# A change to a kernel

A Trainium2 kernel in Tile. Each change is traced through the code before it is run; then its result is given, and at the end why.

## The inputs

From the reference program:

~~~python
D_MODEL = 1024
BATCH = 1
SEQ = 2048
DEPTH = 1
CHUNK = 64
QBLOCK = 128
MIX_WIDTH = D_MODEL
DIFF_HEADS = 4
DIFF_DH = 64
DIFF_VD = 2 * DIFF_DH
FOX_HEADS = 8
FOX_DH = 64
ROPE_THETA = 500000.0
ROPE_DIM = DIFF_DH // 4
D_FF = ((8 * D_MODEL // 3 + 255) // 256) * 256
EPS = 1e-5
NEG = -1e30
DIFF_QK_W = DIFF_HEADS * 2 * DIFF_DH
DIFF_V_W = DIFF_HEADS * DIFF_VD
FOX_W = FOX_HEADS * FOX_DH
PROJ_W = 2 * DIFF_QK_W + DIFF_V_W + 3 * FOX_W + FOX_HEADS
SPLITS = (DIFF_QK_W,
          2 * DIFF_QK_W,
          2 * DIFF_QK_W + DIFF_V_W,
          2 * DIFF_QK_W + DIFF_V_W + FOX_W,
          2 * DIFF_QK_W + DIFF_V_W + 2 * FOX_W,
          2 * DIFF_QK_W + DIFF_V_W + 3 * FOX_W)
kernel_name = "hybrid_diffattn_forgetting_attn_block"
_drawn_inputs = setup_inputs
def setup_inputs(seed: int = 0) -> dict:
    key = jax.random.key(seed)
    ks = jax.random.split(key, 16)
    f32 = jnp.float32
    nrm = lambda k, shp, s: jax.random.normal(k, shp, f32) * s
    return {
        "x": jax.random.normal(ks[0], (BATCH, SEQ, D_MODEL), f32),
        "norm1_g": 1.0 + nrm(ks[1], (DEPTH, D_MODEL), 0.02),
        "w_in": nrm(ks[2], (DEPTH, D_MODEL, PROJ_W), D_MODEL ** -0.5),
        "b_f": 3.0 + nrm(ks[3], (DEPTH, FOX_HEADS), 0.5),
        "lam_q1": nrm(ks[4], (DEPTH, DIFF_DH), 0.1),
        "lam_k1": nrm(ks[5], (DEPTH, DIFF_DH), 0.1),
        "lam_q2": nrm(ks[6], (DEPTH, DIFF_DH), 0.1),
        "lam_k2": nrm(ks[7], (DEPTH, DIFF_DH), 0.1),
        "subln_g": 1.0 + nrm(ks[8], (DEPTH, DIFF_VD), 0.02),
        "w_out": nrm(ks[9], (DEPTH, MIX_WIDTH, D_MODEL), MIX_WIDTH ** -0.5),
        "norm2_g": 1.0 + nrm(ks[10], (DEPTH, D_MODEL), 0.02),
        "w_gate": nrm(ks[11], (DEPTH, D_MODEL, D_FF), D_MODEL ** -0.5),
        "w_up": nrm(ks[12], (DEPTH, D_MODEL, D_FF), D_MODEL ** -0.5),
        "w_down": nrm(ks[13], (DEPTH, D_FF, D_MODEL), D_FF ** -0.5),
        "normf_g": 1.0 + nrm(ks[14], (D_MODEL,), 0.02),
    }
def setup_inputs(seed=0):
    import zlib
    import numpy as np
    out = dict(_drawn_inputs(seed))
    spreads = {}
    factors = {'lam_k1': 3.37, 'lam_q2': 3.594, 'subln_g': 5.005, 'norm2_g': 4.461, 'normf_g': 2.875}
    for name, (base, spread) in spreads.items():
        noise = np.random.default_rng([zlib.crc32(name.encode()), seed]).standard_normal(out[name].shape)
        drawn = base * np.exp(spread * noise) if base else spread * noise
        out[name] = __import__('jax').numpy.asarray(drawn.astype(out[name].dtype))
    for name, factor in factors.items():
        out[name] = (out[name] * factor).astype(out[name].dtype)
    return out
~~~

## The kernel

This version passes the check below. Parts that the changes do not touch are left out, as marked.

~~~python
import math
from contextlib import ExitStack
from functools import partial
import numpy as np
import concourse.bass as bass
import concourse.tile as tile
from concourse import mybir
from concourse.masks import make_identity
from concourse._compat import with_exitstack
F32 = mybir.dt.float32
F32R = mybir.dt.float32r
BF16 = mybir.dt.bfloat16
AF = mybir.ActivationFunctionType
ALU = mybir.AluOpType
PSUM = bass.MemoryType.PSUM
P = 128
S = 2048
D = 1024
DK = D // P
NT = S // P
NCH = S // 512
DH = 64
VD = 128
NDIFF = 4
NFOX = 8
ROPE = 16
THETA = 500000.0
FF = 2816
NF = FF // P
PW = 3080
EPS = 1e-5
NEG = -1e30
# ... lines 33 to 39 stand in the diff
FIN_F = 3
FIN2_D = 3
SQ = 9
# ... lines 43 to 50 stand in the diff
LOOK_D = 3.25
OVER_F = 1.0
OVER_D = 0.5
LAM_INIT = 0.8 - 0.6 * math.exp(0.0)
O_DQ, O_DK, O_DV, O_FQ, O_FK, O_FV = 0, 512, 1024, 1536, 2048, 2560
@with_exitstack
def block_kernel(
    ctx: ExitStack,
    tc: tile.TileContext,
    x: bass.AP,
    norm1_g: bass.AP,
    w_e: bass.AP,
    w_t: bass.AP,
    b_f: bass.AP,
    lam_q1: bass.AP,
    lam_k1: bass.AP,
    lam_q2: bass.AP,
    lam_k2: bass.AP,
    subln_g: bass.AP,
    w_out: bass.AP,
    norm2_g: bass.AP,
    w_gate: bass.AP,
    w_up: bass.AP,
    w_down: bass.AP,
    normf_g: bass.AP,
    rope: bass.AP,
    out: bass.AP,
# ... lines 78 to 84 stand in the diff
    dram = ctx.enter_context(tc.tile_pool(name="dram", bufs=1, space=bass.MemoryType.DRAM))
    def f32(ap):
        return ap.bitcast(F32)
    ident = const.tile([P, P], F32, name="ident")
    make_identity(nc, ident)
    identb = const.tile([P, P], BF16, name="identb")
    nc.vector.tensor_copy(identb, ident)
    causal = const.tile([P, P], BF16, name="causal")
    nc.vector.memset(causal, 0.0)
    nc.gpsimd.affine_select(
        out=causal, in_=causal, pattern=[[-1, P]], base=0, channel_multiplier=1,
        compare_op=ALU.is_ge, fill=NEG,
    )
    chunked = const.tile([P, 64], BF16, name="chunked")
    nc.vector.memset(chunked, 0.0)
    nc.vector.memset(chunked[0:64, :], NEG)
    mhalf = const.tile([P, 8], F32, name="mhalf")
    nc.vector.memset(mhalf, -0.5)
    gcol = const.tile([P, 2, DK], F32, name="gcol")
    sublnb = const.tile([P, VD], F32, name="sublnb")
    neglam = const.tile([P, 1], F32, name="neglam")
    fq_d = [dram.tile([8, 2, DH, 2, 256], F32, name=f"fq_d{g}") for g in range(4)]
    fk_d = [dram.tile([2, P, S], F32, name=f"fk_d{g}") for g in range(4)]
    dq_d = dram.tile([8, 8, DH, 2, 256], F32, name="dq_d")
    dk_d = dram.tile([2, 8 * DH, S], F32, name="dk_d")
    dv_d = dram.tile([S, NDIFF, VD], F32, name="dv_d")
# ... lines 111 to 116 stand in the diff
    def split_psum(hi, lo, ps):
        nc.scalar.copy(hi, ps)
        nc.vector.tensor_sub(lo, ps, f32(hi))
    with ExitStack() as c1:
        raw = c1.enter_context(tc.tile_pool(name="rawA", bufs=3))
        hpool = c1.enter_context(tc.tile_pool(name="hT", bufs=1))
        wp = c1.enter_context(tc.tile_pool(name="wA", bufs=14))
        cA = c1.enter_context(tc.tile_pool(name="cA", bufs=1))
        psT = c1.enter_context(tc.tile_pool(name="psTA", bufs=2, space=PSUM))
        psM = c1.enter_context(tc.tile_pool(name="psMA", bufs=6, space=PSUM))
        def slot(shape, dt, name):
            return wp.tile(shape, dt, name=name, tag="w4k")
        hTh, hTl = [], []
        for c in range(NCH):
            hTh.append(hpool.tile([P, DK, 512], F32R, name=f"hTh{c}"))
            hTl.append(hpool.tile([P, DK, 512], F32R, name=f"hTl{c}"))
        def load_x(t):
            xt = slot([P, D], F32, "xt")
            nc.sync.dma_start(out=xt, in_=x[t * P:(t + 1) * P, :])
            return xt
        def norm(xt, on_act):
            ss = small.tile([P, 1], F32, name="ss")
            r = small.tile([P, 1], F32, name="rstd")
            if on_act:
                s2 = small.tile([P, 2], F32, name="s2")
                for h in range(2):
                    pj = psM.tile([P, 512], F32, name="psM")
                    nc.scalar.activation(pj, xt[:, h * 512:(h + 1) * 512], AF.Square, accum_out=s2[:, h:h + 1])
                nc.vector.tensor_add(ss, s2[:, 0:1], s2[:, 1:2])
                rstd_of(r, ss, 1)
                nc.scalar.activation(xt, xt, AF.Copy, scale=r)
            else:
                sq = slot([P, D], F32, "sq")
                nc.vector.tensor_tensor_reduce(sq, xt, xt, 1.0, 0.0, ALU.mult, ALU.add, ss)
                rstd_of(r, ss, 1)
                nc.vector.tensor_scalar(xt, xt, r, None, ALU.mult)
        def norm_two(rows):
            rs = []
            for xt in rows:
                ss = small.tile([P, 1], F32, name="ss")
                r = small.tile([P, 1], F32, name="rstd")
                s2 = small.tile([P, 2], F32, name="s2")
                pj = psM.tile([P, 512], F32, name="psM")
                nc.scalar.activation(pj, xt[:, 0:512], AF.Square, accum_out=s2[:, 0:1])
                sq = slot([P, 512], F32, "sqh")
                b = xt[:, 512:1024]
                nc.vector.tensor_tensor_reduce(sq, b, b, 1.0, 0.0, ALU.mult, ALU.add, s2[:, 1:2])
                nc.gpsimd.tensor_tensor(ss, s2[:, 0:1], s2[:, 1:2], ALU.add)
                rstd_of(r, ss, 1)
                rs.append(r)
            for xt, r in zip(rows, rs):
                nc.scalar.activation(xt[:, 0:512], xt[:, 0:512], AF.Copy, scale=r)
                nc.vector.tensor_scalar(xt[:, 512:1024], xt[:, 512:1024], r, None, ALU.mult)
        def turn(c, rows, k):
            ps = psT.tile([P, 512], F32, name="psT")
            for t4 in range(4):
                nc.tensor.transpose(ps[:, t4 * P:(t4 + 1) * P], rows[t4][:, k * P:(k + 1) * P], ident)
            nc.scalar.activation(hTh[c][:, k, :], ps, AF.Copy, scale=gcol[:, 0, k:k + 1])
            nc.vector.scalar_tensor_tensor(
                hTl[c][:, k, :], ps, gcol[:, 0, k:k + 1], f32(hTh[c][:, k, :]), ALU.mult, ALU.subtract)
        def turn_two(c, h, rows):
            hs = slice(h * 256, (h + 1) * 256)
            for k0 in range(0, DK, 2):
                ps = psT.tile([P, 512], F32, name="psT")
                for ki in range(2):
                    for i in range(2):
                        nc.tensor.transpose(ps[:, (2 * ki + i) * P:(2 * ki + i + 1) * P],
                                            rows[i][:, (k0 + ki) * P:(k0 + ki + 1) * P], ident)
                for ki in range(2):
                    k = k0 + ki
                    pv = ps[:, ki * 256:(ki + 1) * 256]
                    nc.scalar.activation(hTh[c][:, k, hs], pv, AF.Copy, scale=gcol[:, 0, k:k + 1])
                    nc.vector.scalar_tensor_tensor(
                        hTl[c][:, k, hs], pv, gcol[:, 0, k:k + 1], f32(hTh[c][:, k, hs]), ALU.mult, ALU.subtract)
        def raw_e(e):
            r = raw.tile([P, DK, P], F32, name="wraw", tag="wraw")
            nc.sync.dma_start(out=r, in_=w_e[e])
            return r
        def split_e(r):
            hi = slot([P, DK, P], F32R, "whi")
            lo = slot([P, DK, P], F32R, "wlo")
            nc.scalar.copy(hi, r)
            nc.vector.tensor_sub(lo, r, f32(hi))
            return hi, lo
        def load_e(e):
            return split_e(raw_e(e))
        def load_t(off, n):
            ws = []
            for k in range(DK):
                r = raw.tile([P, 520], F32, name="wraw2", tag="wraw")
                nc.sync.dma_start(out=r[:, 0:n], in_=w_t[k * P:(k + 1) * P, off:off + n])
                w = slot([P, 2, 520], F32R, "wt")
                nc.scalar.copy(w[:, 0, 0:n], r[:, 0:n])
                nc.vector.tensor_sub(w[:, 1, 0:n], r[:, 0:n], f32(w[:, 0, 0:n]))
                ws.append(w)
            return ws
        def mm3(ps, k, lh, ll, rh, rl):
            nc.tensor.matmul(ps, lh, rh, start=k == 0, stop=False)
            nc.tensor.matmul(ps, lh, rl, start=False, stop=False)
            nc.tensor.matmul(ps, ll, rh, start=False, stop=k == DK - 1)
        def e_major(w, c, ps=None, cs=slice(0, 512)):
            if ps is None:
                ps = psM.tile([P, 512], F32, name="psM")
            for k in range(DK):
                mm3(ps[:, cs], k, w[0][:, k, :], w[1][:, k, :], hTh[c][:, k, cs], hTl[c][:, k, cs])
            return ps
        def t_major(ws, t, lo, n):
            c, o = t // 4, (t % 4) * P
            ps = psM.tile([P, 512], F32, name="psM")
            for k in range(DK):
                mm3(ps[:, 0:n], k, hTh[c][:, k, o:o + P], hTl[c][:, k, o:o + P],
                    ws[k][:, 0, lo:lo + n], ws[k][:, 1, lo:lo + n])
# ... lines 229 to 244 left out
        rows = [load_x(0), load_x(1)]
# ... lines 246 to 248 left out
        ps = psM.tile([P, 512], F32, name="psM")
# ... lines 250 to 263 left out
        for c in range(NCH):
            nxt = [load_x(4 * c + 4 + i) for i in range(4)] if c + 1 < NCH else None
            for e in range(4):
# ... lines 267 to 275 left out
                hl = slot([P, 2, 512], F32R, "hl")
# ... lines 277 to 290 left out
        nxt = w4_
        for e in range(4):
            w = nxt
            if e < 3:
                nxt = load_e(5 + e)
            else:
                wt = load_t(0, 520)
            for c in range(NCH):
                ps = e_major(w, c)
                hl = slot([P, 2, 512], F32R, "hl")
# ... lines 301 to 316 left out
        nc.scalar.activation(es, es, AF.Exp, scale=-1.0)
# ... lines 318 to 320 left out
        def forget_sums():
# ... lines 322 to 324 left out
            for c in range(NCH):
                ps = psT.tile([P, 512], F32, name="psT")
                for t4 in range(4):
                    nc.tensor.transpose(ps[0:NFOX, t4 * P:(t4 + 1) * P], zs[:, c * 4 + t4, :], ident)
                cs = slot([NFOX, 512], F32, "cs")
# ... lines 330 to 342 left out
        nxt = load_e(10)
        for c in range(NCH):
# ... lines 345 to 360 left out
            for i in range(2):
                hl = slot([P, 2, 512], F32R, "hl")
# ... lines 363 to 365 left out
        for e in range(6):
            w = nxt
            if e < 5:
                nxt = load_e(11 + e)
            else:
                wt = load_t(520, 512)
            for c in range(NCH):
                ps = e_major(w, c)
                hl = slot([P, 2, 512], F32R, "hl")
                split_psum(hl[:, 0, :], hl[:, 1, :], ps)
                put = put_queries if e < 3 else put_comps
# ... lines 377 to 382 left out
    with ExitStack() as c2:
        def pool(name, bufs):
            return c2.enter_context(tc.tile_pool(name=name, bufs=bufs, reuse_waits="tile"))
        kp, qp, cp, sq, vp = pool("kp", 3), pool("qp", 3), pool("cp", 6), pool("sq", SQ), pool("vp", 3)
        sp, pt, ob, zp = pool("sp", SP), pool("pt", PT), pool("ob", 2), pool("zp", 1)
        psS = c2.enter_context(tc.tile_pool(name="psS", bufs=4, space=PSUM, reuse_waits="tile"))
        psP = c2.enter_context(tc.tile_pool(name="psP", bufs=3, space=PSUM, reuse_waits="tile"))
        psO = c2.enter_context(tc.tile_pool(name="psO", bufs=1, space=PSUM, reuse_waits="tile"))
# ... lines 391 to 401 left out
        def load_group(g, b, later=None):
            cols = slice(b * 1024, (b + 1) * 1024)
            ks = kp.tile([P, 2, 1024], F32R, name="ks")
            kh, kl = (dk_d[i][g * P:(g + 1) * P, cols] if g < NDIFF else fk_d[g - NDIFF][i][:, cols] for i in range(2))
# ... lines 406 to 410 left out
            rows = slice(b * 8, (b + 1) * 8)
# ... lines 412 to 426 left out
        def values_of(g, rows):
            if g >= NDIFF:
                h = (g - NDIFF) * 2
                v = vp.tile([P, 8, 256], F32R, name="v", tag="v")
                src = fv_d[:, h:h + 2].rearrange("(t p) h c d -> p t (h c d)", p=P)[:, rows]
# ... lines 432 to 436 left out
        def begin(g, j, n):
# ... lines 438 to 440 left out
            src = (dq_d[2 * g:2 * g + 2, j] if g < NDIFF else fq_d[g - NDIFF][j]).rearrange("m r h t -> r m (h t)")
# ... lines 442 to 446 left out
        def scores(u, s):
# ... lines 448 to 454 left out
            st = [None, None]
            for m in range(2):
                u.p[s, m] = [(lo, hi, (sq if m or u.n < FIRST else sp).tile([P, 1024], F32, name="p_sb")) for lo, hi in halves]
            for a, cw in chunks:
                pss = [psS.tile([P, 512], F32, name="psS") for _ in range(2)]
                mw = max(cw, 256)
                ks, _, cks = u.kv[a // 1024]
                cols = slice(a % 1024, a % 1024 + mw)
                last = a + cw == w
# ... lines 464 to 471 left out
                for m in range(2):
                    lo, hi, pt_ = [e for e in u.p[s, m] if e[0] <= a < e[1]][0]
                    ov = pt_[:, a - lo:a - lo + cw]
                    if fox:
                        mx = small.tile([P, 1], F32, name="mx", bufs=8)
# ... lines 477 to 480 left out
                    else:
                        mx = small.tile([P, 1], F32, name="mx", bufs=8)
# ... lines 483 to 490 left out
            def expo(m, i):
                lo, hi, pt_ = u.p[s, m][i]
                pv = pt_[:, 0:hi - lo]
                acc = u.l[:, 1 - s, m:m + 1] if nh == 1 else lp[:, i, m:m + 1]
# ... lines 495 to 509 left out
        def p_of(u, s, m, kt):
            a = kt * P
            lo, hi, t = [e for e in u.p[s, m] if e[0] <= a < e[1]][0]
# ... lines 513 to 525 left out
        def values(u):
# ... lines 527 to 531 left out
            def pv(m, kt, i, th):
                st, sp_ = count[0] == 0, count[0] == total - 1
# ... lines 534 to 555 left out
            def end(osb):
                mo = ob.tile([P, 2, VD], F32, name="mo")
                po = psP.tile([P, 2, 2, P], F32, name="po", tag="psP")
# ... lines 559 to 569 left out
                else:
                    for s in range(2):
                        nc.tensor.transpose(po[:, 1 - s, 0, :], osb[:, 0, s * P:(s + 1) * P], ident)
                    ss = small.tile([P, 2], F32, name="oss")
                    le = small.tile([P, 2], F32, name="ole")
                    for s in range(2):
                        nc.scalar.activation(mo[:, s, :], po[:, s, 0, :], AF.Square, accum_out=ss[:, s:s + 1])
                    nc.gpsimd.tensor_tensor(le, u.l[:, :, 0], u.l[:, :, 0], ALU.mult)
                    nc.gpsimd.tensor_scalar(le, le, EPS, 0.0, ALU.mult, ALU.add)
                    nc.gpsimd.tensor_scalar(ss, ss, 1.0 / VD, 0.0, ALU.mult, ALU.add)
                    nc.gpsimd.tensor_tensor(ss, ss, le, ALU.add)
                    nc.gpsimd.tensor_tensor(ss, ss, mhalf[:, 0:2], ALU.pow)
                    late.append((clock[0] + FIN2_D, u.n, 1, partial(scaled, mo, po, ss)))
                    return
                store(mo)
            def scaled(mo, po, ss):
                for s in range(2):
                    nc.scalar.activation(mo[:, s, :], po[:, s, 0, :], AF.Copy, scale=ss[:, s:s + 1])
                nc.gpsimd.tensor_tensor(mo, mo, sublnb.unsqueeze(1).broadcast_to([P, 2, VD]), ALU.mult)
                store(mo)
            def store(mo):
                c0 = u.g * VD if u.g < NDIFF else NDIFF * VD + (u.g - NDIFF) * VD
                rows = mix_d[2 * u.j * P:(2 * u.j + 2) * P, c0:c0 + VD].rearrange("(b p) c -> p b c", p=P)
                nc.gpsimd.dma_start(out=rows, in_=mo)
            step = 0
            for k0 in range(0, nk, 2):
                for m in range(nm):
                    ps = psP.tile([P, 512], F32, name="ps", tag="psP")
                    lastg = k0 == nk - 2
                    for i in range(2):
                        for s in range(2):
                            if lastg and i == 1 and s == 1:
                                continue
                            nc.tensor.transpose(
                                ps[:, (2 * i + s) * P:(2 * i + s + 1) * P],
                                p_of(u, s, m, k0 + i), ident)
# ... lines 606 to 612 left out
                    if fox:
                        hi = th[:, 0].rearrange("p a b -> p (a b)")[:, 0:n]
                        lo = th[:, 1].rearrange("p a b -> p (a b)")[:, 0:n]
                    step += 1
                    clock[0] += 1
                    if fox and not lastg and step % POOL_EVERY == 1:
                        pf = ob.tile([P, 512], F32, name="pf")
                        nc.scalar.copy(pf, ps)
                        nc.gpsimd.tensor_scalar(hi, pf, 1.0, 0.0, ALU.mult, ALU.add)
                        nc.gpsimd.tensor_sub(lo, pf, f32(hi))
                        lag = POOL_LAG
                    elif fox:
                        split_psum(hi, lo, ps[:, 0:n])
                        lag = PV_LAG
                    else:
                        nc.scalar.copy(th.rearrange("p a b -> p (a b)")[:, 0:n], ps[:, 0:n])
                        lag = PV_LAG_D
                    late.append((clock[0] + lag, u.n, 0, partial(pair, m, k0, th)))
                    run_late(clock[0])
                    yield
        order = [4, 5, 6, 7, 0, 1, 2, 3]
        units = [(g, j) for g in order for j in range(8)]
        waiting = []
        loaded = {order[0]: [load_group(order[0], 0, waiting)]}
        made = [begin(*units[n], n) for n in range(3)]
        loaded[order[0]].append(load_group(order[0], 1, waiting))
# ... lines 639 to 643 left out
        def score_stream():
            for i in range(2 * len(units)):
                g, j = units[i // 2]
                if i % 2 == 0:
                    while len(made) < min(i // 2 + 2, len(units)):
                        g_, j_ = units[len(made)]
                        made.append(begin(g_, j_, len(made)))
                    if i // 2 % 8 == LOAD_AT and order.index(g) + 1 < len(order):
                        nxt = order[order.index(g) + 1]
                        loaded[nxt] = [load_group(nxt, 0)]
                    if i // 2 % 8 == HALF_AT and g != order[0]:
                        loaded[g].append(load_group(g, 1))
# ... lines 656 to 661 left out
                for k, _ in enumerate(steps):
# ... lines 663 to 666 left out
                    yield i + (k + 1) / n
            while todo:
                todo.pop(0)()
            yield 2.0 * len(units) + 4
        stream = score_stream()
        at = [0.0]
        def advance(to):
            while at[0] < min(to, 2.0 * len(units) + 4):
                at[0] = next(stream)
        for i, (g, j) in enumerate(units):
            base = 2 * i + (LOOK_F if g >= NDIFF else LOOK_D)
            advance(base)
            n = (j + 1) * (2 if g >= NDIFF else 1)
            for k, _ in enumerate(values(made[i])):
                advance(base + 2.0 * (k + 1) / n)
            made[i] = None
        while late:
            run_late(1 << 20)
# ... lines 685 to 886 stand in the diff
    w = np.asarray(w_in)[0]
    qk = w[:, O_DQ:O_DV].reshape(D, 16, DH)
    cols = [w[:, O_FQ:O_FK], w[:, O_FK:O_FV], qk[:, :, 0:8].reshape(D, P), qk[:, :, 8:16].reshape(D, P)]
    for m in (0, 8):
        for d in (16, 32, 48):
            cols.append(qk[:, m:m + 8, d:d + 16].reshape(D, P))
# ... lines 893 to 898 stand in the diff
    return np.stack([np.cos(ang), np.sin(ang)]).astype(np.float32)
def kernel(**inputs):
    import concourse.bacc as _bacc
    from concourse.bass_utils import run_bass_kernel_spmd as _run
    nc = _bacc.Bacc("TRN2", target_bir_lowering=False, num_devices=1)
# ... lines 904 to 909 stand in the diff
        args.append(nc.dram_tensor(f"in_{name}_dram", a.shape, mybir.dt.from_np(a.dtype), kind="ExternalInput").ap())
    args.append(nc.dram_tensor("out_0_dram", (1, S, D), F32, kind="ExternalOutput").ap())
    with tile.TileContext(nc) as tc:
        block_kernel(tc, *args)
    r = _run(nc, [arrays], core_ids=[0])
    return r.results[0]["out_0_dram"]
~~~

## The check

Each version is built for the chip and then run in the instruction-level simulator with its race detector on. The run must end, and the outputs must be finite and agree with the reference within bounds. A version can fail by a data race, a semaphore race, a deadlock, NaN or inf, wrong values, a read of memory that it has not written, or a refusal by the build. The simulator fills memory that was never written with NaN and refuses most reads of bytes that still belong to an earlier tile. Tile gives a tile its slot at its first write; tiles of one tag take their slots in the order in which the code first writes them, while other ready work may be reordered; a deadlock over slots is found when the kernel is built. The race detector takes semaphore waits and drains, with what follows from them, as order. Queue order serves between TensorE's matmuls and transposes, except in the row-tile case below; on another engine it does not order a compute instruction's write after an earlier compute instruction's read, whatever the distance. It also counts as data races, when nothing orders them, two engines on one PSUM bank and 32-partition quadrant, reads included; two matmuls from different row tiles of one tiling mode into one bank and quadrant; and two Pool instructions in which different Q7 cores both read or both write the same 16 partitions, the cores being counted from each operand's start partition. A wait on an engine's compute instruction covers its earlier compute instructions. Most reads of SBUF or PSUM bytes last written under another tensor's name are refused, padding included.

## Change 1, to the kernel above

~~~diff
--- before.py
+++ after.py
@@ -33,7 +33,6 @@
 POOL_EVERY = 5
 POOL_LAG = 5
 HALF_AT = 2
-HALVES = (0, 1)
 LOAD_AT = 4
 PV_LAG = 3
 PV_LAG_D = 2
@@ -43,8 +42,6 @@
 FIRST = 2
 SP = 9
 PT = 5
-MIX_AHEAD = 2
-GU_AT = 0
 TURNS = ((), (), (0, 1, 2, 3), (4, 5, 6, 7))
 FIN_D = 1
 LOOK_F = 3.25
@@ -78,7 +75,7 @@
 ):
     nc = tc.nc
     x, w_out = x[0], w_out[0]
-    w_gate, w_up, w_down = w_gate[0], w_up[0], w_down[0]
+    w_down = w_down[0]
     out = out[0]
     const = ctx.enter_context(tc.tile_pool(name="const", bufs=1))
     small = ctx.enter_context(tc.tile_pool(name="small", bufs=4))
@@ -111,6 +108,10 @@
     fv_d = dram.tile([S, NFOX, 2, DH], F32, name="fv_d")
     ck_d = dram.tile([NFOX, S], F32, name="ck_d")
     mix_d = dram.tile([S, D], F32, name="mix_d")
+    x1_d = dram.tile([S, D], F32, name="x1_d")
+    h2_d = dram.tile([NCH, 2, 2, P, 4, 256], F32, name="h2_d")
+    a_d = dram.tile([2, 7, NF // 4 + 1, P, 2, 512], F32, name="a_d")
+    wd_d = dram.tile([7, NF // 4 + 1, P, 2, 512], F32, name="wd_d")
     def rstd_of(dst, ss, n, eps=EPS, mean=1.0 / D):
         nc.gpsimd.tensor_scalar(dst, ss, mean, eps, ALU.mult, ALU.add)
         nc.gpsimd.tensor_tensor(dst, dst, mhalf[:, 0:n], ALU.pow)
@@ -685,202 +686,339 @@
     with ExitStack() as c3:
         def pool(name, bufs):
             return c3.enter_context(tc.tile_pool(name=name, bufs=bufs, reuse_waits="tile"))
-        rawC, hp0, w4, hp1 = pool("rawC", 4), pool("hp0", 1), pool("w4", 20), pool("hp1", 1)
-        x1p, afp = pool("x1p", 9), pool("afp", 2)
-        psT = c3.enter_context(tc.tile_pool(name="psTC", bufs=2, space=PSUM, reuse_waits="tile"))
-        psM = c3.enter_context(tc.tile_pool(name="psMC", bufs=6, space=PSUM, reuse_waits="tile"))
-        def slot(shape, dt, name):
-            return w4.tile(shape, dt, name=name, tag="w4")
-        def load_w(src, shape):
-            r = rawC.tile(shape, F32, name="rawc", tag="rawc")
-            nc.sync.dma_start(out=r, in_=src)
-            hi = slot(shape, F32R, "whi")
-            lo = slot(shape, F32R, "wlo")
-            nc.scalar.copy(hi, r)
-            nc.vector.tensor_sub(lo, r, f32(hi))
-            return hi, lo
-        def prep_wo(n):
-            return [load_w(w_out[k * P:(k + 2) * P, n * 512:(n + 1) * 512].rearrange("(k p) c -> p k c", p=P),
-                           [P, 2, 512]) for k in range(0, DK, 2)]
-        def new_mix():
-            return [(p.tile([P, DK, 512], F32R, name="mh", tag="h2h"),
-                     p.tile([P, DK, 512], F32R, name="ml", tag="h2l")) for p in (hp0, hp1)]
-        def prep_mix(half, t8, mT):
-            mh, ml = mT[t8 // 4]
-            t = half * 8 + t8
-            mx = rawC.tile([P, DK, P], F32, name="mx", tag="rawc")
+        mp, xp, rawO, wop, hp = pool("mT", 3), pool("xO", 3), pool("rawO", 4), pool("wO", 1), pool("hO", 4)
+        psT = c3.enter_context(tc.tile_pool(name="psTO", bufs=3, space=PSUM, reuse_waits="tile"))
+        psM = c3.enter_context(tc.tile_pool(name="psMO", bufs=5, space=PSUM, reuse_waits="tile"))
+        mixT, wo = {}, {}
+        def prep_mix(t):
+            if t % 4 == 0:
+                mixT[t // 4] = (mp.tile([P, DK, 512], F32R, name="mh", tag="mh"),
+                                mp.tile([P, DK, 512], F32R, name="ml", tag="ml"))
+            mh, ml = mixT[t // 4]
+            mx = rawO.tile([P, DK, P], F32, name="mx", tag="rawO")
             nc.sync.dma_start(out=mx.rearrange("p k c -> p (k c)"), in_=mix_d[t * P:(t + 1) * P, :])
-            tt = slice(t8 % 4 * P, (t8 % 4 + 1) * P)
+            tt = slice(t % 4 * P, (t % 4 + 1) * P)
             for q in range(2):
                 qs = slice(q * 4, q * 4 + 4)
                 ps = psT.tile([P, 512], F32, name="psT")
                 for k in range(4):
                     nc.tensor.transpose(ps[:, k * P:(k + 1) * P], mx[:, q * 4 + k, :], ident)
                 split_psum(mh[:, qs, tt], ml[:, qs, tt], ps.rearrange("p (a b) -> p a b", b=P))
-        def load_gu(fg):
-            fs = slice(fg * P, (fg + 2) * P)
-            wg, wu = [], []
-            for kk in range(2):
-                rows_ = slice(kk * 512, (kk + 1) * 512)
-                wg.append(load_w(w_gate[rows_, fs].rearrange("(k p) f -> p k f", p=P), [P, 4, 256]))
-                wu.append(load_w(w_up[rows_, fs].rearrange("(k p) f -> p k f", p=P), [P, 4, 256]))
-            return wg, wu
-        mT = new_mix()
-        for t8 in range(MIX_AHEAD):
-            prep_mix(HALVES[0], t8, mT)
-        wo = prep_wo(0)
-        for half in HALVES:
-            x1 = []
-            h2h, h2l = [], []
-            def out_proj(t8, n):
-                mh, ml = mT[t8 // 4]
-                tt = slice(t8 % 4 * P, (t8 % 4 + 1) * P)
-                if n == 0:
-                    xt = x1p.tile([P, D], F32, name="x1")
-                    x1.append(xt)
-                    t = half * 8 + t8
-                    nc.sync.dma_start(out=xt, in_=x[t * P:(t + 1) * P, :])
-                ps = psM.tile([P, 512], F32, name="psM")
-                for k in range(DK):
-                    wh, wl = wo[k // 2][0][:, k % 2, :], wo[k // 2][1][:, k % 2, :]
-                    nc.tensor.matmul(ps, mh[:, k, tt], wh, start=k == 0, stop=False)
-                    nc.tensor.matmul(ps, mh[:, k, tt], wl, start=False, stop=False)
-                    nc.tensor.matmul(ps, ml[:, k, tt], wh, start=False, stop=k == DK - 1)
-                xs = x1[t8][:, n * 512:(n + 1) * 512]
-                nc.vector.tensor_add(xs, ps, xs)
-            def turn_h2(t2):
-                hh, hl = h2h[t2 // 2], h2l[t2 // 2]
-                cols = slice(t2 % 2 * 256, (t2 % 2 + 1) * 256)
-                rows = []
-                for i in range(2):
-                    xt = x1[t2 * 2 + i]
-                    hn = slot([P, D], F32, "hn")
-                    ss = small.tile([P, 1], F32, name="ss")
-                    nc.scalar.activation(hn, xt, AF.Square, accum_out=ss)
-                    r = small.tile([P, 1], F32, name="rstd")
-                    rstd_of(r, ss, 1)
-                    nc.scalar.activation(hn, xt, AF.Copy, scale=r)
-                    rows.append(hn)
-                for k0 in range(0, DK, 2):
+        def prep_wo(n, k):
+            r = rawO.tile([P, 2, 512], F32, name="wor", tag="rawO")
+            nc.sync.dma_start(out=r, in_=w_out[k * P:(k + 2) * P, n * 512:(n + 1) * 512].rearrange(
+                "(k p) c -> p k c", p=P))
+            hi = wop.tile([P, 2, 512], F32R, name=f"woh{n}{k}")
+            lo = wop.tile([P, 2, 512], F32R, name=f"wol{n}{k}")
+            nc.scalar.copy(hi, r)
+            nc.vector.tensor_sub(lo, r, f32(hi))
+            wo[n, k] = (hi, lo)
+        rows = {}
+        def out_proj(t, n):
+            mh, ml = mixT[t // 4]
+            tt = slice(t % 4 * P, (t % 4 + 1) * P)
+            if n == 0:
+                rows[t] = xp.tile([P, D], F32, name="x1")
+                nc.sync.dma_start(out=rows[t], in_=x[t * P:(t + 1) * P, :])
+            ps = psM.tile([P, 512], F32, name="psM")
+            for k in range(DK):
+                wh, wl = (w[:, k % 2, :] for w in wo[n, k // 2 * 2])
+                nc.tensor.matmul(ps, mh[:, k, tt], wh, start=k == 0, stop=False)
+                nc.tensor.matmul(ps, mh[:, k, tt], wl, start=False, stop=False)
+                nc.tensor.matmul(ps, ml[:, k, tt], wh, start=False, stop=k == DK - 1)
+            xs = rows[t][:, n * 512:(n + 1) * 512]
+            nc.vector.tensor_add(xs, ps, xs)
+        def second_norm(t):
+            xt = rows[t]
+            nc.gpsimd.dma_start(out=x1_d[t * P:(t + 1) * P, :], in_=xt)
+            hn = hp.tile([P, D], F32, name="hn", tag="hO")
+            ss = small.tile([P, 1], F32, name="ss")
+            nc.scalar.activation(hn, xt, AF.Square, accum_out=ss)
+            r = small.tile([P, 1], F32, name="rstd")
+            rstd_of(r, ss, 1)
+            nc.scalar.activation(hn, xt, AF.Copy, scale=r)
+            rows[t] = hn
+        def turn_h2(t2):
+            for kh in range(2):
+                b = hp.tile([P, 4, 256], F32, name="h2b", tag="hO")
+                for k0 in range(0, 4, 2):
                     ps = psT.tile([P, 512], F32, name="psT")
                     for ki in range(2):
                         for i in range(2):
+                            k = kh * 4 + k0 + ki
                             nc.tensor.transpose(ps[:, (2 * ki + i) * P:(2 * ki + i + 1) * P],
-                                                rows[i][:, (k0 + ki) * P:(k0 + ki + 1) * P], ident)
+                                                rows[2 * t2 + i][:, k * P:(k + 1) * P], ident)
                     for ki in range(2):
-                        k = k0 + ki
+                        k = kh * 4 + k0 + ki
                         pv = ps[:, ki * 256:(ki + 1) * 256]
-                        oh = hh[:, k, cols]
-                        nc.scalar.activation(oh, pv, AF.Copy, scale=gcol[:, 1, k:k + 1])
-                        nc.vector.scalar_tensor_tensor(hl[:, k, cols], pv, gcol[:, 1, k:k + 1], f32(oh),
-                                                       ALU.mult, ALU.subtract)
-            for t8 in range(8):
-                out_proj(t8, 0)
-                if t8 + MIX_AHEAD < 8:
-                    prep_mix(half, t8 + MIX_AHEAD, mT)
-                if t8 == 4:
-                    wo1 = prep_wo(1)
-            wo = wo1
-            for t8 in range(8):
-                out_proj(t8, 1)
-                if t8 == GU_AT:
-                    nxt = load_gu(0)
-                if t8 % 4 == 3:
-                    p = hp0 if t8 == 3 else hp1
-                    h2h.append(p.tile([P, DK, 512], F32R, name="h2h", tag="h2h"))
-                    h2l.append(p.tile([P, DK, 512], F32R, name="h2l", tag="h2l"))
-                    turn_h2(t8 // 2 - 1)
-                if t8 % 4 == 3:
-                    turn_h2(t8 // 2)
-            def keep(ins):
-                return tc.keep_in_program_order(ins) if final else ins
-            def square_sum(t8, n0, n1, ss):
-                xs = x1[t8][:, n0:n1]
-                sq = slot([P, D], F32, "fsq")
-                sn = small.tile([P, 1], F32, name="ss")
-                keep(nc.vector.tensor_tensor_reduce(sq[:, n0:n1], xs, xs, 1.0, 0.0 if ss is None else ss,
-                                                    ALU.mult, ALU.add, sn))
-                return sn
-            def finish(t8, o, r):
-                t = half * 8 + t8
-                keep(nc.vector.scalar_tensor_tensor(o, x1[t8], r, normfb, ALU.mult, ALU.mult))
-                nc.sync.dma_start(out=out[t * P:(t + 1) * P, :], in_=o)
-            def finish_last(t8, r):
-                t = half * 8 + t8
-                o = slot([P, D], F32, "fo")
-                xt = x1[t8]
-                nc.gpsimd.tensor_mul(xt[:, 0:512], xt[:, 0:512], normfb[:, 0:512])
-                nc.scalar.activation(o[:, 0:512], xt[:, 0:512], AF.Copy, scale=r)
-                nc.scalar.dma_start(out=out[t * P:(t + 1) * P, 0:512], in_=o[:, 0:512])
-                keep(nc.vector.scalar_tensor_tensor(o[:, 512:1024], xt[:, 512:1024], r, normfb[:, 512:1024],
-                                                    ALU.mult, ALU.mult))
-                nc.sync.dma_start(out=out[t * P:(t + 1) * P, 512:1024], in_=o[:, 512:1024])
-            pend = []
-            if half == HALVES[0]:
-                normfb = x1p.tile([P, D], F32, name="normfb", bufs=1)
-                nc.sync.dma_start(out=normfb, in_=normf_g.partition_broadcast(P))
-            for fg in range(0, NF, 2):
-                wg, wu = nxt
-                wd = [load_w(w_down[(fg + fi) * P:(fg + fi + 1) * P, :], [P, D]) for fi in range(2)]
-                a = {}
-                for fi in range(2):
-                    cs = slice(fi * P, (fi + 1) * P)
-                    for c in range(2):
-                        pss = []
-                        for w in (wg, wu):
-                            ps = psM.tile([P, 512], F32, name="psM")
-                            for k in range(DK):
-                                wh, wl = w[k // 4][0][:, k % 4, cs], w[k // 4][1][:, k % 4, cs]
-                                nc.tensor.matmul(ps, wh, h2h[c][:, k, :], start=k == 0, stop=False)
-                                nc.tensor.matmul(ps, wh, h2l[c][:, k, :], start=False, stop=False)
-                                nc.tensor.matmul(ps, wl, h2h[c][:, k, :], start=False, stop=k == DK - 1)
-                            pss.append(ps)
-                        af = afp.tile([P, 512], F32, name="af")
-                        nc.scalar.activation(af, pss[0], AF.Silu)
-                        nc.vector.tensor_mul(af, af, pss[1])
-                        aa = slot([P, 2, 512], F32R, "aa")
-                        nc.scalar.copy(aa[:, 0, :], af)
-                        nc.vector.tensor_sub(aa[:, 1, :], af, f32(aa[:, 0, :]))
-                        a[fi, c] = aa
-                if fg + 2 < NF:
-                    nxt = load_gu(fg + 2)
-                elif half == HALVES[0]:
-                    mT = new_mix()
-                    for t8 in range(MIX_AHEAD):
-                        prep_mix(HALVES[1], t8, mT)
-                    wo = prep_wo(0)
-                final = half == HALVES[1] and fg == NF - 2
-                for t in range(8):
-                    c, ts_ = t // 4, slice((t % 4) * P, (t % 4 + 1) * P)
-                    last = final and t == 7
-                    ss = None
-                    for n0, n1 in ((0, 512), (512, 768), (768, 1024)) if last else ((0, 512), (512, 1024)):
-                        ns = slice(n0, n1)
-                        ps = psM.tile([P, 512], F32, name="psM")
-                        pv = ps[:, 0:n1 - n0]
-                        for fi in range(2):
-                            ah, al = a[fi, c][:, 0, ts_], a[fi, c][:, 1, ts_]
-                            nc.tensor.matmul(pv, ah, wd[fi][0][:, ns], start=fi == 0, stop=False)
-                            nc.tensor.matmul(pv, ah, wd[fi][1][:, ns], start=False, stop=False)
-                            nc.tensor.matmul(pv, al, wd[fi][0][:, ns], start=False, stop=fi == 1)
-                        keep(nc.vector.tensor_add(x1[t][:, ns], pv, x1[t][:, ns]))
-                        if last:
-                            ss = square_sum(t, n0, n1, ss)
-                    if fg == NF - 2:
-                        if not last:
-                            fo = slot([P, D], F32, "fo")
-                            ss = small.tile([P, 1], F32, name="ss")
-                            nc.scalar.activation(fo, x1[t], AF.Square, accum_out=ss)
-                        r = small.tile([P, 1], F32, name="rstd")
-                        rstd_of(r, ss, 1)
-                        if pend:
-                            finish(*pend.pop())
-                        if last:
-                            finish_last(t, r)
+                        if ki:
+                            nc.vector.tensor_scalar(b[:, k0 + ki, :], pv, gcol[:, 1, k:k + 1], None, ALU.mult)
                         else:
-                            pend.append((t, fo, r))
-                if pend:
-                    finish(*pend.pop())
+                            nc.scalar.activation(b[:, k0 + ki, :], pv, AF.Copy, scale=gcol[:, 1, k:k + 1])
+                nc.gpsimd.dma_start(out=h2_d[t2 // 2, kh, t2 % 2], in_=b)
+        prep_mix(0)
+        for k in range(0, DK, 2):
+            prep_wo(0, k)
+        prep_mix(1)
+        for t in range(NT):
+            out_proj(t, 0)
+            if t == 0:
+                for k in range(0, DK, 2):
+                    prep_wo(1, k)
+            if t + 2 < NT:
+                prep_mix(t + 2)
+            out_proj(t, 1)
+            if t % 2 == 0 and t:
+                turn_h2(t // 2 - 1)
+            second_norm(t)
+        turn_h2(NT // 2 - 1)
+    with ExitStack() as c4:
+        def pool(name, bufs):
+            return c4.enter_context(tc.tile_pool(name=name, bufs=bufs, reuse_waits="tile"))
+        hop, rawp, opp, t2p, np_ = pool("hop", 1), pool("rawF", 6), pool("opF", 7), pool("t2", 18), pool("nf", 1)
+        psF = c4.enter_context(tc.tile_pool(name="psF", bufs=8, space=PSUM, reuse_waits="tile"))
+        ORDER = ("P1", "P2", "P6", "P5", "P7", "P3", "P4")
+        T_OF = dict(P1="B11", P2="B21", P3="B22", P4="T4", P5="T1", P6="T2", P7="T3")
+        PLACE = {p: n for n, p in enumerate(("P7", "P4", "P1", "P2", "P6", "P5", "P3"))}
+        def raw(shape, name):
+            return rawp.tile(shape, F32, name=name, tag="raw")
+        def t2(name):
+            return t2p.tile([P, 512], F32, name=name, tag="t2")
+        def bank():
+            return psF.tile([P, 512], F32, name="psF", tag="psF")
+        def split(hi, lo, src):
+            nc.scalar.copy(hi, src)
+            nc.vector.tensor_sub(lo, src, f32(hi))
+        ops_h = {}
+        def new_h2():
+            for p in sorted(PLACE, key=PLACE.get):
+                ops_h[p] = (hop.tile([P, 4, 512], F32R, name=f"hh{p}"), hop.tile([P, 4, 512], F32R, name=f"hl{p}"))
+        def prep_h2(half):
+            for q in range(2):
+                cs = slice(q * 256, (q + 1) * 256)
+                def put(p, src):
+                    hi, lo = ops_h[p]
+                    split(hi[:, :, cs], lo[:, :, cs], src)
+                b = {}
+                for kh, c in ((0, 0), (1, 0), (0, 1), (1, 1)):
+                    b[kh, c] = raw([P, 4, 256], "h2r")
+                    nc.sync.dma_start(out=b[kh, c], in_=h2_d[half * 2 + c, kh, q])
+                b11, b21, b12, b22 = b[0, 0], b[1, 0], b[0, 1], b[1, 1]
+                put("P1", b11)
+                yield
+                put("P2", b21)
+                nc.gpsimd.tensor_tensor(b11, b12, b11, ALU.subtract)
+                yield
+                nc.gpsimd.tensor_tensor(b12, b22, b12, ALU.subtract)
+                put("P5", b11)
+                yield
+                nc.vector.tensor_sub(b11, b22, b11)
+                put("P6", b11)
+                yield
+                put("P7", b12)
+                nc.gpsimd.tensor_tensor(b21, b21, b11, ALU.subtract)
+                yield
+                put("P3", b22)
+                yield
+                put("P4", b21)
+                yield
+        def load_gate_up(n):
+            out = []
+            for w in (w_gate, w_up):
+                r = [raw([P, 2, 512], "wr") for _ in range(2)]
+                for f in range(2):
+                    nc.sync.dma_start(out=r[f], in_=w[n, :, f])
+                out.append(r)
+            return out
+        def sums(a11, a12, a21, a22, eng):
+            s = {p: t2(f"s{p}") for p in ("P5", "P6", "P7", "P3")}
+            eng(s["P5"], a21, a22, ALU.add)
+            eng(s["P6"], s["P5"], a11, ALU.subtract)
+            eng(s["P7"], a11, a21, ALU.subtract)
+            eng(s["P3"], a12, s["P6"], ALU.subtract)
+            return dict(s, P1=a11, P2=a12, P4=a22)
+        def strassen_in(r, dst):
+            s = sums(r[0][:, 0], r[0][:, 1], r[1][:, 0], r[1][:, 1], nc.gpsimd.tensor_tensor)
+            A, B, C = None, None, None
+            for p in ORDER:
+                o = opp.tile([P, 2, 512], F32R, name="wop", tag="op")
+                split(o[:, 0, :], o[:, 1, :], s[p])
+                hh, hl = ops_h[p]
+                if p == "P1":
+                    A = bank()
+                elif p == "P2":
+                    C = bank()
+                elif p == "P5":
+                    B = bank()
+                acc = dict(P2=C, P5=B, P3=B).get(p, A)
+                first = p in ("P1", "P2", "P5")
+                for k in range(4):
+                    ks_ = slice(k * P, (k + 1) * P)
+                    st, sp_ = first and k == 0, k == 3
+                    nc.tensor.matmul(acc, o[:, 0, ks_], hh[:, k, :], start=st, stop=False, skip_group_check=not first)
+                    nc.tensor.matmul(acc, o[:, 0, ks_], hl[:, k, :], start=False, stop=False,
+                                     skip_group_check=not first)
+                    nc.tensor.matmul(acc, o[:, 1, ks_], hh[:, k, :], start=False, stop=sp_,
+                                     skip_group_check=not first)
+                if p == "P1":
+                    u1 = t2("u1")
+                    nc.scalar.copy(u1, A)
+                elif p == "P2":
+                    nc.vector.tensor_add(dst[0], C, u1)
+                elif p == "P6":
+                    u2 = t2("u2")
+                    nc.scalar.copy(u2, A)
+                elif p == "P7":
+                    u3 = t2("u3")
+                    nc.scalar.copy(u3, A)
+                    nc.vector.tensor_add(dst[2], B, u3)
+                elif p == "P3":
+                    nc.vector.tensor_add(dst[1], B, u2)
+            return A
+        def gate_up(half, n, w):
+            g = [t2("g") for _ in range(4)]
+            gl = strassen_in(w[0], g)
+            for i in range(4):
+                nc.scalar.activation(g[i], g[i] if i < 3 else gl, AF.Silu)
+            u = [t2("u") for _ in range(3)]
+            ul = strassen_in(w[1], u)
+            for i in range(3):
+                (nc.vector if i else nc.gpsimd).tensor_mul(g[i], g[i], u[i])
+            nc.vector.tensor_mul(g[3], g[3], ul)
+            b11, b12, b22, b21 = g
+            po = nc.gpsimd.dma_start
+            pt_ = nc.gpsimd.tensor_tensor
+            def put(p, src):
+                po(out=a_d[half, PLACE[p], n // 2, :, n % 2, :], in_=src)
+            t1, t2_, t3, t4 = t2("t"), t2("t"), t2("t"), t2("t")
+            pt_(t1, b12, b11, ALU.subtract)
+            put("P1", b11)
+            put("P5", t1)
+            pt_(t2_, b22, t1, ALU.subtract)
+            pt_(t3, b22, b12, ALU.subtract)
+            put("P6", t2_)
+            put("P3", b22)
+            put("P7", t3)
+            nc.vector.tensor_sub(t4, b21, t2_)
+            put("P2", b21)
+            put("P4", t4)
+        def down_sums(n):
+            r = []
+            for f in (n, n + NF // 2):
+                r.append(raw([P, 2, 512], "wd"))
+                nc.sync.dma_start(out=r[-1].rearrange("p a b -> p (a b)"), in_=w_down[f * P:(f + 1) * P, :])
+            s = sums(r[0][:, 0], r[1][:, 0], r[0][:, 1], r[1][:, 1], nc.vector.tensor_tensor)
+            for p in ("P5", "P6", "P7", "P3"):
+                nc.sync.dma_start(out=wd_d[PLACE[p], n // 2, :, n % 2, :], in_=s[p])
+        def down(half, between):
+            xs = {}
+            for t in range(8):
+                for i in range(2):
+                    xs[t, i] = t2("x1")
+                    nc.sync.dma_start(out=xs[t, i], in_=x1_d[(half * 8 + t) * P:(half * 8 + t + 1) * P,
+                                                            i * 512:(i + 1) * 512])
+            sqs = {}
+            def add(acc, i, j):
+                for b in range(4):
+                    xt = xs[4 * j + b, i]
+                    nc.vector.tensor_add(xt, acc[b], xt)
+            def square(t, i):
+                sq = t2("sq")
+                ss = small.tile([P, 1], F32, name="ssf", bufs=20)
+                nc.scalar.activation(sq, xs[t, i], AF.Square, accum_out=ss)
+                sqs[t, i] = ss
+            def finish(t):
+                ss = small.tile([P, 1], F32, name="ss")
+                r = small.tile([P, 1], F32, name="rstd")
+                nc.gpsimd.tensor_tensor(ss, sqs[t, 0], sqs[t, 1], ALU.add)
+                rstd_of(r, ss, 1)
+                for i in range(2):
+                    nc.vector.scalar_tensor_tensor(xs[t, i], xs[t, i], r, normfb[:, i * 512:(i + 1) * 512],
+                                                   ALU.mult, ALU.mult)
+                    rows_ = slice((half * 8 + t) * P, (half * 8 + t + 1) * P)
+                    nc.sync.dma_start(out=out[rows_, i * 512:(i + 1) * 512], in_=xs[t, i])
+            A, B, C = None, None, None
+            for p in ORDER:
+                if p == "P1":
+                    A = [bank() for _ in range(4)]
+                elif p == "P2":
+                    C = [bank() for _ in range(4)]
+                elif p == "P5":
+                    B = [bank() for _ in range(4)]
+                acc = dict(P2=C, P5=B, P3=B).get(p, A)
+                first = p in ("P1", "P2", "P5")
+                for n0 in range(0, NF // 2, 2):
+                    nn = min(2, NF // 2 - n0)
+                    ra, rw = raw([P, 2, 512], "ar"), raw([P, 2, 512], "wr")
+                    nc.sync.dma_start(out=ra[:, 0:nn], in_=a_d[half, PLACE[p], n0 // 2, :, 0:nn, :])
+                    if p in ("P1", "P2", "P4"):
+                        f0, i = dict(P1=(0, 0), P2=(NF // 2, 0), P4=(NF // 2, 1))[p]
+                        src = w_down[(f0 + n0) * P:(f0 + n0 + nn) * P, i * 512:(i + 1) * 512]
+                        nc.sync.dma_start(out=rw[:, 0:nn], in_=src.rearrange("(a p) c -> p a c", p=P))
+                    else:
+                        nc.sync.dma_start(out=rw[:, 0:nn], in_=wd_d[PLACE[p], n0 // 2, :, 0:nn, :])
+                    ah, al, wh, wl = (opp.tile([P, 2, 512], F32R, name=x_, tag="op") for x_ in ("ah", "al", "wh", "wl"))
+                    split(ah[:, 0:nn], al[:, 0:nn], ra[:, 0:nn])
+                    split(wh[:, 0:nn], wl[:, 0:nn], rw[:, 0:nn])
+                    for n in range(nn):
+                        for b in range(4):
+                            bs = slice(b * P, (b + 1) * P)
+                            st, sp_ = first and n0 + n == 0, n0 + n == NF // 2 - 1
+                            nc.tensor.matmul(acc[b], ah[:, n, bs], wh[:, n, :], start=st, stop=False,
+                                             skip_group_check=not first)
+                            nc.tensor.matmul(acc[b], ah[:, n, bs], wl[:, n, :], start=False, stop=False,
+                                             skip_group_check=not first)
+                            nc.tensor.matmul(acc[b], al[:, n, bs], wh[:, n, :], start=False, stop=sp_,
+                                             skip_group_check=not first)
+                    if between:
+                        next(between, None)
+                if p == "P1":
+                    add(A, 0, 0)
+                elif p == "P2":
+                    add(C, 0, 0)
+                elif p == "P6":
+                    add(A, 0, 1)
+                    for b in range(4):
+                        square(b, 0)
+                elif p == "P5":
+                    add(B, 1, 1)
+                elif p == "P7":
+                    add(A, 1, 1)
+                    for b in range(4):
+                        square(4 + b, 1)
+                elif p == "P3":
+                    add(B, 0, 1)
+                    for b in range(4):
+                        square(4 + b, 0)
+                        finish(4 + b)
+                elif p == "P4":
+                    add(A, 1, 0)
+                    for b in range(4):
+                        square(b, 1)
+                        finish(b)
+        normfb = np_.tile([P, D], F32, name="normfb")
+        nc.sync.dma_start(out=normfb, in_=normf_g.partition_broadcast(P))
+        new_h2()
+        for _ in prep_h2(0):
+            pass
+        nxt = load_gate_up(0)
+        for half in range(2):
+            for n in range(NF // 2):
+                w = nxt
+                gate_up(half, n, w)
+                if n + 1 < NF // 2:
+                    nxt = load_gate_up(n + 1)
+                if half == 0:
+                    down_sums(n)
+            between = None
+            if half == 0:
+                new_h2()
+                between = prep_h2(1)
+            down(half, between)
+            if half == 0:
+                for _ in between:
+                    pass
+                nxt = load_gate_up(0)
 _INS = ['x', 'norm1_g', 'w_e', 'w_t', 'b_f', 'lam_q1', 'lam_k1', 'lam_q2', 'lam_k2', 'subln_g', 'w_out',
         'norm2_g', 'w_gate', 'w_up', 'w_down', 'normf_g', 'rope']
 def lay_out(w_in):
@@ -893,6 +1031,9 @@
     e = np.concatenate(cols, axis=1).reshape(DK, P, 16, P).transpose(2, 1, 0, 3)
     t = np.concatenate([w[:, O_FV:PW], w[:, O_DV:O_FQ]], axis=1)
     return np.ascontiguousarray(e), np.ascontiguousarray(t)
+def lay_out_ffn(w):
+    w = np.asarray(w)[0].reshape(2, 4, P, 2, NF // 2, P)
+    return np.ascontiguousarray(w.transpose(4, 2, 3, 0, 1, 5)).reshape(NF // 2, P, 2, 2, 512)
 def rope_tables():
     inv = (THETA ** (-np.arange(0, ROPE, 2, dtype=np.float64) / ROPE)).astype(np.float32)
     ang = (np.arange(S, dtype=np.float32)[None, :] * inv[:, None]).astype(np.float64)
@@ -904,6 +1045,7 @@
     arrays, args = {}, []
     given = dict(inputs, rope=rope_tables())
     given["w_e"], given["w_t"] = lay_out(inputs["w_in"])
+    given["w_gate"], given["w_up"] = lay_out_ffn(inputs["w_gate"]), lay_out_ffn(inputs["w_up"])
     for name in _INS:
         a = np.ascontiguousarray(given[name])
         arrays[f"in_{name}_dram"] = a
~~~

### Trace

1. Inventory, in diff order.
 - Constants `HALVES`, `MIX_AHEAD` and `GU_AT` go.
 - `w_gate` and `w_up` are no longer indexed with `[0]`.
 - DRAM tiles `x1_d`, `h2_d`, `a_d` and `wd_d` are new.
 - Context `c3` becomes output projection plus second norm: pools `mT` 3, `xO` 3, `rawO` 4, `wO` 1, `hO` 4, with PSUM 3+5.
 - Context `c4` is new: `hop` 1, `rawF` 6, `opF` 7, `t2` 18, `nf` 1, `psF` 8. It computes both FFN products with a seven-product scheme.
 - The host side adds `lay_out_ffn`.

2. Removed names. The old users of the three constants were all in the replaced block. The `keep_in_program_order` calls of that block went with it and carried no data. Closed by the printed hunk; the left-out lines precede this phase.

3. Weight layout. `reshape(2, 4, P, 2, NF // 2, P)` has axes (kh, k, p, f, n, col). `transpose(4, 2, 3, 0, 1, 5)` gives (n, p, f, kh, k, col), folded to (11, 128, 2, 2, 512). `w[n, :, f]` is [128, 2, 512], matching `raw([P, 2, 512])`. Column `k*128+col` matches `ks_`. Feature tile n of half f is tile n+11f, which `(n, n + NF // 2)` in `down_sums` also uses.

4. Input product algebra. A is W transposed: `sums(r[0][:, 0], r[0][:, 1], r[1][:, 0], r[1][:, 1])` passes (f0,k0), (f0,k1), (f1,k0), (f1,k1). P5 = a21+a22, P6 = P5-a11, P7 = a11-a21, P3 = a12-P6. In `prep_h2`, b11 becomes T1 = b12-b11, b12 becomes T3 = b22-b12, b11 becomes T2 = b22-T1, and b21 becomes b21-T2. Does any overwrite come before a needed read? P1 and P2 are put before T1; P5 is put before b11 turns into T2; P4 uses b21 after T2. None does. P4 has reversed sign, so C21 = P1+P6+P7+P4.

5. Collection of that product. `dst[0]` = P2+u1 is C11. u2 = P1+P6, u3 = u2+P7, `dst[2]` = P5+u3 is C22, and `dst[1]` = P5+P3+u2 is C12. The returned A is C21. `b11, b12, b22, b21 = g` has that same order.

6. PSUM flags. Is A cleared between P1 and P6? `first` holds only for P1, P2 and P5, and start needs k == 0. C and B are separate tiles taken while A is still live, hence in other banks than A's, so the starts of P2 and P5 clear other banks. The Trainium skill's PSUM page says reads and ScalarE/VectorE writes leave the written bits alone and that a synchronised mid-group read is allowed. P6, P7 and P4 therefore add, and P3 adds on P5. `skip_group_check` marks exactly the reopened products.

7. Down product. A is W_down transposed: `sums(r[0][:, 0], r[1][:, 0], r[0][:, 1], r[1][:, 1])` is (F0,D0), (F1,D0), (F0,D1), (F1,D1). Direct reads are P1 = (0,0), P2 = (F1,D0), P4 = (F1,D1), which agree. The stored activations are t1 = b12-b11, t2_ = b22-t1, t3 = b22-b12, t4 = b21-t2_. `add(acc, i, j)` has i as D half and j as token half: C11 gets P1 and P2; C12 gets A after P6, then P5+P3; C22 gets P5, then A after P7; C21 gets A after P4. At P5, B is read before P3 is added, which is wanted.
 Squares: (b,0) after P6, (4+b,1) after P7, (4+b,0) after P3, (b,1) after P4, each after that block's final add.

8. DRAM coverage. `h2_d` is written for t2 0..7 at [t2//2, kh, t2%2], and read at [half*2+c, kh, q], the same 16 blocks. `a_d` has 6 pair slots; n = 10 writes slot 5 index 0. At n0 = 10, nn = 1, and the DMA, splits and matmuls use `0:nn` only. The unwritten index 1 of slot 5 is never read. `wd_d` holds P5, P6, P7 and P3, exactly those fetched there, all written during half 0. Tile tracks these DRAM tiles, so the loads wait for the stores.

9. `c3` at t = 0, 2 and 15. `prep_mix(0)` and `(1)` precede the loop; t = 0 loads `wo[1, k]` before `out_proj(t, 1)`. At t = 2, `turn_h2(0)` needs hn0, hn1 and two `h2b`: 4 slots of `hO`. hn2 comes afterwards and takes a slot freed by the turn. At t = 14 the turn is 6, and after t = 15 it is 7. Three `mT` groups suffice, since only the group of t and that of t+2 are needed.

10. PSUM bank in `turn_h2`. ScalarE reads columns 0:256 and VectorE 256:512 of the same `psT` bank, now without the old data dependency. Can they overlap? Tile serializes any same-bank pair of two engines within a tensor, reads included. No collision.

11. `rawF`, 6 slots. Main loop: four prefetched weight tiles plus two from `down_sums` is 6. In `down`, four `h2r` tiles live across yields plus `ra`, `rw` is again 6. The q = 1 loads follow every read of the q = 0 tiles. The puts overwrite `hop` tiles whose readers are half-0 matmuls already traced. No cycle.

12. `t2`, 18 slots. The second `strassen_in` peaks near 4 g, 4 s, 3 partial and 3 u tiles: 14. `down` holds 16 `x1` tiles and rotates `sq` through two. Would a strict ring deadlock here? Slots come from a free pool, so a released `sq` slot is taken and not that of a live `x1`. `ssf` has 20 slots for 16 values.

13. `psF`, 8 banks. A and C take 8 at P2. B at P5 needs four, and `add(C, 0, 0)` has already released C's. The free pool serves this too. `strassen_in` needs 3, plus the held `gl`.

14. SBUF. New `c4`: 14×8192 + 6×4096 + 7×4096 + 18×2048 + 4096 = 208896 bytes. New `c3`: 98304+12288+16384+65536+16384 = 208896. Old `c3`: 16384+32768+81920+32768+40960+4096 = 208896, equal. `ssf` adds 20×32 = 640. Printed constants are 1792; printed small tiles other than `ssf` come to 896. The sum is 212224 against about 212,800 (about 208 KiB), leaving about 600 for small tiles in left-out lines. That remainder cannot be settled.

15. Operand legality. Pool operations read only SBUF tiles: sums, `g[0]*u[0]`, t1 to t3, and those of `prep_h2`, `finish` and `rstd_of`. `tensor_mul(g[3], g[3], ul)` has one PSUM input, and so do the VectorE `tensor_add` calls of `c3` and `c4`. Matmul outputs are 512 fp32 columns, one bank. DMAs touch SBUF and DRAM only.

16. Precision. Sums are formed in fp32 and split into hi and lo afterwards, so each product keeps three terms. One level raises rounding by a small factor; nothing cancels catastrophically.

17. Weighing. No order, content or algebra fault was found. The riskiest new access is the reopened accumulation in A across P1, P6, P7 and P4, closed by `first = p in ("P1", "P2", "P5")` with separate banks. The remaining doubts are the few hundred bytes of SBUF and the error bound. The forecast is a pass.

Verdict before the run: it passes the check (chance of passing: 82 in 100).

### Result

The version passed the check. It also gave the right result on a Trainium2 chip.

## Why change 1 passed

A near version deadlocked:

~~~text
DeadlockException: Deadlock detected!
Tile mx_16103 (needed by I-16104, InstDMACopy from kernel.py::699) is waiting for a slot of tag 'rawO' of pool 'rawO' (bufs=4); all of that tag's slots are held by mx_15725, mx_15803, mx_15915, mx_15993.
Tile psT_15689 (needed by I-15690, InstMatmult from kernel.py::749) is waiting for a slot of tag 'psT' (without tag= or offset=, a tile's tag is its name) of pool 'psTO' (bufs=3); all of that tag's slots are held by psT_15666, psT_15673, psT_15682.
Tile h2b_15665 (needed by I-15671, InstActivation from kernel.py::757) is waiting for a slot of tag 'hO' of pool 'hO' (bufs=4); all of that tag's slots are held by hn_15422, hn_15500, hn_15580, hn_15658.
[cut]
~~~

From that version to this one:

~~~diff
--- before.py
+++ after.py
@@ -769,7 +769,7 @@
                 prep_mix(t + 2)
             out_proj(t, 1)
+            if t % 2 == 0 and t:
+                turn_h2(t // 2 - 1)
             second_norm(t)
-            if t % 2 and t > 1:
-                turn_h2(t // 2 - 1)
         turn_h2(NT // 2 - 1)
     with ExitStack() as c4:
~~~

The easiest place to break is pool `hO`. Its 4 slots, by `hp = pool("hO", 4)`, serve both `hn` and `h2b` under `tag="hO"`. Each `turn_h2` reads two `hn` tiles and writes two `h2b` tiles.

`if t % 2 == 0 and t:` stands before `second_norm(t)`. At t = 2, `turn_h2(0)` therefore runs with only hn0 and hn1 live, so both `h2b` tiles have slots, and hn2 is written afterwards. At t = 4 the live pair is hn2 and hn3. After the loop `turn_h2(NT // 2 - 1)` finds hn14 and hn15.

The near version turned at odd t, after `second_norm(t)`. At t = 3, hn0 to hn3 fill the tag before `turn_h2(0)` writes its first `h2b`. hn0 and hn1 cannot be released, because that same turn still has to transpose them into a fourth `psT` tile, and the 3 slots of `psT` wait to be evacuated into `h2b`. The message shows it: `h2b_15665` waits, and the holders are `hn_15422`, `hn_15500`, `hn_15580`, `hn_15658`. The wait on `psT_15689` is part of the cycle: banks wait to be evacuated into `h2b`, and the turn's last transposes wait for a bank. The wait on `mx_16103` is likely a follower: later loads queue behind them.

The deciding rule, that tiles of one tag take slots in code order and keep them until their last access, comes from the check's statement and the message.

The reopened sums hold through `first = p in ("P1", "P2", "P5")` and separate banks.

The trace in hindsight. The forecast was right. Step 9 decided it: it counted two `hn` and two `h2b` at t = 2 in the 4 slots of `hO`, with hn2 afterwards. That is the exact count the near version breaks, although the trace ranked the accumulation in A as riskier. Recounted: 208896 bytes for each of `c3`, `c4` and the old block, and a printed total of 212224 against about 212,800.

The build settles the SBUF doubt of step 14, which rested on small tiles in left-out lines. The value check and the chip run settle step 16's judgement on rounding and the flag reasoning of step 6 for these inputs. Steps 12 and 13 took the free pool from Tile's description; the build found no deadlock in `t2` or `psF`.

To carry over. Where two kinds of tile share one tag and a step reads the first kind while writing the second, count the live tiles at the first such step in code order, and check whether the producer's next tile is written before or after it.
